# A change to a kernel

A Trainium2 kernel in raw Bass for eight cores. Each change is traced through the code before it is run; then its result is given, and at the end why.

## The inputs

From the reference program:

~~~python
D_MODEL = 1024
BATCH = 16
SEQ = 256
DEPTH = 2
DEC_BATCH = 8
DEC_SEQ = 2048
GRID_W = 64
CHUNK = 64
H_A = 4
DK_A = 128
DV_A = 128
D_A = H_A * DV_A
H_B = 4
DK_B = 128
DV_B = 128
D_B = H_B * DV_B
D_MIX = D_A + D_B
D_FF = 2816
ROPE_BASE = 10000.0
EPS = 1e-6
GATE_FLOOR = 1e-12
IN_SIZES = [H_A * DK_A, H_A * DK_A, H_A * DK_A, D_A, D_A, H_B * DK_B, H_B * DK_B, D_B, D_B]
IN_OFFSETS = [int(v) for v in np.cumsum(IN_SIZES)[:-1]]
D_IN = int(sum(IN_SIZES))
def setup_inputs(seed: int = 0) -> dict:
    key = jax.random.key(seed)
    ks = jax.random.split(key, 20)
    nrm = lambda k, shape, s: jax.random.normal(k, shape, jnp.float32) * s
    base_logit = jnp.log(2.0 ** (5.0 + jnp.arange(H_B, dtype=jnp.float32)) - 1.0)
    return {
        "x_prompt": nrm(ks[0], (BATCH, SEQ, D_MODEL), 1.0),
        "x_sample": nrm(ks[1], (DEC_BATCH, DEC_SEQ, D_MODEL), 1.0),
        "state_hgrn": nrm(ks[2], (DEC_BATCH, DEPTH, 2, H_A, DK_A, DV_A), 0.5),
        "state_ret": nrm(ks[3], (DEC_BATCH, DEPTH, 2, H_B, DK_B, DV_B), 0.5),
        "c": nrm(ks[4], (DEC_BATCH, D_MODEL), 1.0),
        "c_ctx": nrm(ks[5], (D_MODEL,), 1.0),
        "ada_w": nrm(ks[6], (DEPTH, D_MODEL, 6 * D_MODEL), 0.5 * D_MODEL ** -0.5),
        "ada_b": nrm(ks[7], (DEPTH, 6 * D_MODEL), 0.02),
        "norm_mix": 1.0 + nrm(ks[8], (DEPTH, D_MODEL), 0.05),
        "norm_ffn": 1.0 + nrm(ks[9], (DEPTH, D_MODEL), 0.05),
        "w_in": nrm(ks[10], (DEPTH, D_MODEL, D_IN), D_MODEL ** -0.5),
        "hgrn_lb_logits": nrm(ks[11], (DEPTH, 2, H_A * DK_A), 1.0),
        "hgrn_norm": 1.0 + nrm(ks[12], (DEPTH, D_A), 0.05),
        "ret_decay_logit": base_logit[None, None, :] + nrm(ks[13], (DEPTH, 2, H_B), 0.1),
        "ret_norm": 1.0 + nrm(ks[14], (DEPTH, D_B), 0.05),
        "w_out": nrm(ks[15], (DEPTH, D_MIX, D_MODEL), D_MIX ** -0.5),
        "w_up": nrm(ks[16], (DEPTH, D_MODEL, 2 * D_FF), D_MODEL ** -0.5),
        "w_down": nrm(ks[17], (DEPTH, D_FF, D_MODEL), D_FF ** -0.5),
        "norm_final": 1.0 + nrm(ks[18], (D_MODEL,), 0.05),
    }
~~~

## The kernel

This version passes the check below. Parts that the changes do not touch are left out, as marked.

~~~python
import numpy as np
from contextlib import ExitStack
import concourse.bass as bass
import concourse.mybir as mybir
from concourse.bass_utils import run_bass_kernel_spmd
F32 = mybir.dt.float32
BF16 = mybir.dt.bfloat16
AF = mybir.ActivationFunctionType
ALU = mybir.AluOpType
AX = mybir.AxisListType
NCORES = 8
L = 2
D = 1024
KC = 8
# ... lines 15 to 17 left out
TB = 512
NBLK = 5
T = TB * NBLK
SEQP = 256
SEQS = 2048
# ... lines 23 to 31 left out
P_HN = 168
P_RN = 176
P_RD = 184
NPAR = 200
C_M64 = 0
# ... lines 37 to 59 left out
ORDER1 = ((4, 3, 2, 1, 0), (0, 1, 2, 3, 4))
ORDER2 = ((0, 1, 2, 3, 4), (4, 3, 2, 1, 0))
# ... lines 62 to 64 left out
W_H = 0
W_R = 16384
W_HV = 28672
W_RV = 32768
# ... lines 69 to 73 left out
    def wait_ge(self, sem, value):
        if value > self.passed.get(sem.name, 0):
            self.engine.wait_ge(sem, value)
            self.passed[sem.name] = value
# ... lines 78 to 88 left out
def item(j):
    n, i = divmod(j, 5)
    return n % 2, n // 2, i
class Slot:
    def __init__(self, t):
        self.proj, self.gate, self.first, self.second, self.out = (self.at(t - k) for k in (0, 1, 2, 6, 7))
        self.copy, self.end = self.at(t - 3), self.at(t - 8)
# ... lines 96 to 101 left out
        return []
    return [(0, 16 + i) if i < 32 else (1, i - 32) for i in (2 * t, 2 * t + 1)]
def slot_groups(l, t):
    w = Slot(t)
    g = []
    if w.proj is not None:
        kind, h, i = item(w.proj)
        rope = ORDER1[l][i] > 0
        if kind == 0:
            g += [(("zf", l, w.proj), "A"), (("zb", l, w.proj), "A")]
        else:
# ... lines 113 to 129 stand in the diff
        g += [(("v0", l, w.gate), by), (("v1", l, w.gate), by)]
    if w.out is not None:
        g.append((("ss", l, w.out), "A"))
    for la, j in ada_of(l, t):
        g.append((("ada", la, j), "D"))
    return g
def layer_steps(l):
    steps = []
    for t in range(44):
        steps.append(("slot", t))
        if l == 1 and t == 0:
            steps.append(("last_norm", 0))
    steps += [("slot", 44), ("out", 0), ("slot", 45), ("norm2", 0), ("up", 0, 0, 11), ("slot", 46),
              ("up", 0, 11, NFF), ("slot", 47)]
    for i in range(NBLK):
        if i > 0:
            steps.append(("up", i, 0, NFF))
# ... lines 147 to 169 left out
    C = Counts()
# ... lines 171 to 294 left out
    kind, h, i = item(s)
    return (l * 4 + h) * 4 + len([b for b in ORDER1[l][:i] if b > 0])
def build_program():
# ... lines 298 to 318 left out
    C, FREE = count_events()
    LOADS = ring_loads()
    es = ExitStack()
    with es:
# ... lines 323 to 329 left out
        RH = sb("rh_s", [128, 30720], BF16)
        Qm = [RH[:, d * T:(d + 1) * T] for d in range(2)]
        Km = [RH[:, (2 + d) * T:(3 + d) * T] for d in range(2)]
        Vh = RH[:, 10240:15360].rearrange("p (c k) -> p c k", k=256)
        R1h = RH[:, 15360:20480].rearrange("p (c k) -> p c k", k=128)
        def rhf(off, n):
            return RH[:, off:off + 2 * n].bitcast(F32)
        SG = [rhf(20480 + d * 4096, TB) for d in range(2)]
        LN = [rhf(20480 + d * 4096 + 1024, TB) for d in range(2)]
        BB = [rhf(20480 + d * 4096 + 2048, TB) for d in range(2)]
        EP = [rhf(20480 + d * 4096 + 3072, TB) for d in range(2)]
        QSB = [rhf(28672 + 1024 * i, TB) for i in range(2)]
        tab = rhf(22528, NTAB)
        tq, tk = RH[:, 20480:20992], RH[:, 20992:21504]
        aq, ak, bq, bk = SG[1], QSB[1], LN[0], LN[1]
        ring = RH[:, 0:NRING * RSLOT].rearrange("p (s k) -> p s k", k=RSLOT)
        act = RH[:, 11264:22528].rearrange("p (j t) -> p j t", t=TB)
        RR = sb("rr_s", [128, 16896], BF16)
        qr, kr = RR[:, 0:T], RR[:, T:2 * T]
        Vr = RR[:, 5120:10240].rearrange("p (c k) -> p c k", k=256)
        R1r = RR[:, 10240:12800].rearrange("p (c k) -> p c k", k=128)
        rw = RR[:, 12800:14848].rearrange("p (t k c) -> p t k c", t=2, c=128)
        rvw = RR[:, 14848:16896].rearrange("p (k c) -> p k c", c=256)
        xbuf = [RH[:, 22528:30720].bitcast(F32).rearrange("p (k t) -> p k t", t=TB)]
        xbuf += [RR[:, 8192 * i:8192 * i + 8192].bitcast(F32).rearrange("p (k t) -> p k t", t=TB) for i in range(2)]
        hw = sb("hw_s", [128, 3, KC, 128], BF16)
        hvw = sb("hvw_s", [128, KC, 256], BF16)
        gw = [sb("gw%d_s" % k, [128, KC, 128], BF16) for k in range(2)]
        KT = {2: sb("kt2_s", [128, 4, 128], BF16), 3: sb("kt3_s", [128, 4, 128], BF16)}
        US = {2: sb("u2_s", [128, 9 * 128], F32), 3: sb("u3_s", [128, 9 * 128], F32)}
        U = {k: US[k][:, :].rearrange("p (c k) -> p c k", k=128) for k in US}
        gate = [US[2][:, 0:TB], US[2][:, TB:2 * TB]]
# ... lines 362 to 367 left out
        sqh = sb("sqh_s", [128, TB], BF16)
        rsh = sb("rsh_s", [128, TB], F32)
        sgg = sb("sgg_s", [128, TB], F32)
        och = sb("och_s", [128, TB], BF16)
        ro = sb("ro_s", [128, 4096], BF16)
        rope = [ro[:, 2048 * i:2048 * i + 2048].bitcast(F32).rearrange("p (a t) -> p a t", a=2) for i in range(2)]
        oc = ro[:, :].rearrange("p (k t) -> p k t", t=TB)
# ... lines 375 to 381 left out
        par = sb("par_s", [128, NPAR], F32)
        cst = sb("cst_s", [128, NCST], F32)
        ident = sb("ident_bf", [128, 128], BF16)
        rmat = sb("rmat_bf", [128, 128], BF16)
# ... lines 386 to 395 left out
        mA = sb("mid_s", [128, 2, 40], F32)
        eA = sb("end_s", [128, 2, 43], F32)
# ... lines 398 to 402 left out
        pO = ps("pO", [128, 512], F32)
# ... lines 404 to 418 left out
        def cs(c0, n=128):
            return cst[:, c0:c0 + n]
# ... lines 421 to 426 left out
        def rev(ap):
            return ap[:, ::-1]
        def c3(ap):
            return ap.rearrange("p (c t) -> p c t", t=64)
# ... lines 431 to 448 left out
        def epos(c):
            return c + 1 if c < 8 else c + 2
# ... lines 451 to 474 left out
        prev_o = before([k[1] for k in C.of if k[0] == "o"])
        hgrn_items = [(l, j) for l in range(L) for j in range(NITEM) if item(j)[0] == 0]
        ret_items = [(l, j) for l in range(L) for j in range(NITEM) if item(j)[0] == 1]
        prev_hgrn, prev_ret = before(hgrn_items), before(ret_items)
# ... lines 479 to 500 left out
        def tensor_program(pe):
            pw = Waiter(pe)
# ... lines 503 to 508 left out
            def wait_bank(key):
                a, d = FREE[key]
                pw.wait_ge(s["pj_act"], a)
                pw.wait_ge(s["pj_dve"], d)
                return bank(key)
            def project(w, src, key, nk=KC):
                po = wait_bank(key)
                for kc in range(nk):
                    i = pe.matmul(po[:, :], lhsT=w[:, kc, :], rhs=src[:, kc, :], start=(kc == 0), stop=(kc == nk - 1))
                i.then_inc(s["pj_full"], 1)
            def ada(l, j, w):
                po = wait_bank(("ada", l, j))
# ... lines 521 to 530 left out
            def values(l, j):
# ... lines 532 to 535 left out
                for half in range(2):
                    key = ("v%d" % half, l, j)
                    po = wait_bank(key)
# ... lines 539 to 544 left out
            def transposes(l, j, stage):
                kind, h, i = item(j)
                d, b = stage_of(l, j, stage)
                key = ("t%d" % stage, l, j)
                j1 = j if stage == 2 else s1_item(l, j)
                if kind == 0:
                    pw.wait_ge(s["Km"], C("Km", (l, j1, d)))
                else:
                    pw.wait_ge(s["kr"], C("kr", (l, j1)))
                src = Km[d] if kind == 0 else kr
                wait_bank(key)
                for c in range(4):
                    m = pe.transpose(bank16(key)[:, c, :], src[:, b * TB + c * 128:b * TB + (c + 1) * 128], ident[:, :])
                m.then_inc(s["pj_full"], 1)
            def state_sums(l, j, stage):
                kind, h, i = item(j)
                d, b = stage_of(l, j, stage)
                v = (Vh if kind == 0 else Vr)[:, b * 4:b * 4 + 4, (h % 2) * 128:(h % 2) * 128 + 128]
                pw.wait_ge(s["pj_act"], C("pj_act", ("t%d" % stage, l, j)))
                if kind == 1 and b > 0:
                    pw.wait_ge(s["pj_dve"], C("pj_dve", vkey(l, j, b, 1)))
                else:
                    pw.wait_ge(s["pj_act"], C("pj_act", vkey(l, j, b, 1)))
                if kind == 1 and b == 0:
                    v = Vp[:, :, (h % 2) * 128:(h % 2) * 128 + 128]
                if (l, j, stage) in prev_chain:
                    pw.wait_ge(s["ch"], C("ch", prev_chain[(l, j, stage)]))
                for c in range(n_chunks(kind)):
                    if kind == 0:
                        q, p0 = c // 2, 64 * (c % 2)
                        m = pe.matmul(pchunk(c), lhsT=KT[stage][p0:p0 + 64, q, :], rhs=v[p0:p0 + 64, q, :],
                                      start=True, stop=True)
                    else:
                        m = pe.matmul(pchunk(c), lhsT=KT[stage][:, c, :], rhs=v[:, c, :], start=True, stop=True)
                m.then_inc(s["p%d" % stage], 1)
            def scores(l, j):
# ... lines 581 to 583 left out
                if kind == 1:
                    pw.wait_ge(s["kr"], C("kr", (l, j1)))
                    pw.wait_ge(s["qr"], C("qr", (l, j1)))
                    po = wait_bank(("a", l, j))
# ... lines 588 to 597 left out
                for d in range(2):
                    for c in range(4):
# ... lines 600 to 605 left out
                        for g in range(2):
                            e0 = 64 * g + 32 - late
# ... lines 608 to 611 left out
            def outputs(l, j):
                kind, h, i = item(j)
                b = ORDER2[l][i]
                d1 = FIRST_DIR[l]
                v = (Vh if kind == 0 else Vr)[:, b * 4:b * 4 + 4, (h % 2) * 128:(h % 2) * 128 + 128]
                if (l, j) in prev_o:
                    pw.wait_ge(s["oc"], C("oc", prev_o[(l, j)]))
                if kind == 0:
                    pw.wait_ge(s["am"], C("am", (l, j, 1)))
                else:
                    pw.wait_ge(s["pj_dve"], C("pj_dve", ("a", l, j)))
                    pw.wait_ge(s["qd"], C("qd", (l, j, 1)))
                    pw.wait_ge(s["pj_dve"], C("pj_dve", vkey(l, j, b, 1)))
                pw.wait_ge(s["R2"], C("R2", (l, s1_item(l, j))))
                for c in range(4):
                    for d in range(2 if kind == 0 else 1):
                        pe.matmul(pO[:, c * 128:(c + 1) * 128], lhsT=v[:, c, :], rhs=Am[d][:, c, :],
                                  start=(c == 0 and d == 0), stop=False)
                n = n_chunks(kind)
                w = TB // n
                R1 = (R1h if kind == 0 else R1r)[:, b * n:(b + 1) * n, :]
                for stage, d in ((2, d1), (3, 1 - d1)):
                    if stage == 3:
                        pw.wait_ge(s["R3"], C("R3", (l, j)))
                    for c in range(n):
                        R = R1 if stage == 2 else R3
                        q = blk(Qm[d], b) if kind == 0 else Qd[d]
                        m = pe.matmul(pO[:, c * w:(c + 1) * w], lhsT=R[:, c if d == 0 else n - 1 - c, :],
                                      rhs=q[:, c * w:(c + 1) * w], start=False, stop=(stage == 3 and c == n - 1))
                m.then_inc(s["o"], 1)
            def slot(l, t):
                w = Slot(t)
                if w.proj is not None:
                    j = w.proj
                    kind, h, i = item(j)
                    b = ORDER1[l][i]
                    hb = hT[:, :, b * TB:(b + 1) * TB]
                    if t < 5:
                        pw.wait_ge(s["h"], C("h", (("n1", 0, i) if l == 0 else ("nn", 0, i), KC - 1)))
                    if kind == 0:
                        pw.wait_ge(hw_in, 16 * (l * 4 + h + 1))
                        project(hw[:, 1, :, :], hb, ("zf", l, j))
                        project(hw[:, 2, :, :], hb, ("zb", l, j))
                    else:
                        pw.wait_ge(rw_in, 16 * (l * 4 + h + 1))
                        project(rw[:, 0, :, :], hb, ("q", l, j))
# ... lines 658 to 692 stand in the diff
            pw.wait_ge(setup_dve, 11)
            pw.wait_ge(ada_first, 16)
            for j in range(16):
                ada(0, j, adf[:, j, :, :])
            for i in range(NBLK):
                for kc in range(KC):
                    square_sum(("n1", 0, i), kc)
            for l in range(L):
                for st in layer_steps(l):
                    if st[0] == "slot":
                        slot(l, st[1])
                    elif st[0] == "out":
                        i = st[1]
                        pw.wait_ge(oc_in, 16 * (l * NBLK + i + 1))
                        for f in range(KC):
                            if f % 2 == 0:
                                w = next_load()
                            project(w_tile(w, f % 2), oc, ("out", l, i, f))
# ... lines 711 to 715 left out
                    elif st[0] == "up":
                        i, j0, j1 = st[1:]
                        b = ORDER2[l][i]
                        pw.wait_ge(s["h"], C("h", (("n2", l, i), KC - 1)))
                        hb = hT[:, :, b * TB:(b + 1) * TB]
                        for j in range(j0, j1):
                            w = next_load()
                            project(w_tile(w, 0), hb, ("gate", l, i, j))
# ... lines 724 to 741 left out
        def scalar_program(ac):
# ... lines 743 to 749 left out
            def full(key):
                aw.wait_ge(s["pj_full"], C("pj_full", key))
                return bank(key)
# ... lines 753 to 795 left out
            def keys_out(l, j, stage):
                kind, h, i = item(j)
                d, b = stage_of(l, j, stage)
                key = ("t%d" % stage, l, j)
                full(key)
                if (l, j) in prev_p[stage]:
                    p = prev_p[stage][(l, j)]
                    aw.wait_ge(s["p%d" % stage], C("p%d" % stage, p))
                if stage == 2 and j == 0:
                    aw.wait_ge(s["nmm"], C("nmm", (("n1", 0, 4) if l == 0 else ("nn", 0, 4), KC - 1)))
                if kind == 1:
                    aw.wait_ge(tables, 32 * (l + 1))
                copy_out(key, KT[stage][:, :, :], bank16(key)[:, :, :],
                         None if kind == 0 else sm(O_KCOL + gcols(l, d, h)))
            def values_out(l, j):
# ... lines 811 to 815 left out
                for half in range(2):
                    dst = Vh[:, b * 4 + 2 * half:b * 4 + 2 * half + 2, :] if kind == 0 else Vp[:, 2 * half:2 * half + 2, :]
                    pv = full(("v%d" % half, l, j))
                    ac.activation(out=dst, in_=pv[:, :].rearrange("p (c k) -> p c k", k=256), func=AF.Copy).then_inc(s["pj_act"], 1)
            def stage_states(l, j, stage):
# ... lines 821 to 826 left out
                if kind == 0:
                    e = eA[:, d, 4:9:4] if d == 0 else eA[:, d, 5:0:-4]
                    aw.wait_ge(s["end"], C("end", (l, j if stage == 2 else s1_item(l, j), d)))
# ... lines 830 to 834 left out
                else:
                    mine(ac.activation(out=so[stage][:, 0, :], in_=fin[0], func=AF.Copy))
                    ac.activation(out=so[stage][:, 1, :], in_=fin[1], func=AF.Copy).then_inc(s["so%d" % stage], 1)
                after_mine()
            def slot(l, t):
                w = Slot(t)
                if w.proj is not None:
                    j = w.proj
                    kind, h, i = item(j)
                    b = ORDER1[l][i]
                    if l == 1 and t == 0:
                        aw.wait_ge(s["x_out0"], 32)
                    p = prev_hgrn.get((l, j))
                    if kind == 0:
                        for d, g in enumerate(("zf", "zb")):
                            pz = full((g, l, j))
                            if p is not None:
                                aw.wait_ge(s["k"], C("k", p + (d,)))
                            if t % 5 == 0:
                                aw.wait_ge(s["qr"], s_before("qr", l, j))
                            ac.activation(out=SG[d], in_=pz[:, :], func=AF.Sigmoid).then_inc(s["pj_act"], 1)
                    else:
                        if t % 5 == 0:
                            aw.wait_ge(s["k"], C("k", (l, j - 1, 1)))
                        elif ORDER1[l][i - 1] > 0:
                            aw.wait_ge(s["pj_full"], C("pj_full", ("rq", l, j - 1)))
                        else:
                            aw.wait_ge(s["qr"], C("qr", (l, j - 1)))
                        for g, tmp in (("q", tq), ("k", tk)):
# ... lines 864 to 869 stand in the diff
                        aw.wait_ge(s["Qm"], C("Qm", prev_hgrn[p] + (1,)))
# ... lines 871 to 880 stand in the diff
                    ac.activation(out=sgg[:, :], in_=pg[:, :], func=AF.Sigmoid).then_inc(s["pj_act"], 1)
                if w.proj is not None and kind == 0:
                    for d in range(2):
                        o_ = gcols(l, d, h)
                        aw.wait_ge(s["cl"], C("cl", (l, j, d)))
                        if p is not None:
# ... lines 887 to 892 stand in the diff
                        aw.wait_ge(s["dd"], C("dd", k + (d,)))
                        aw.wait_ge(masked, 12 * (l + 1))
                        if k in prev_hgrn:
                            aw.wait_ge(s["Qm"], C("Qm", prev_hgrn[k] + (d,)))
                        ac.activation(out=EP[d], in_=BB[d], func=AF.Exp).then_inc(s["ep"], 1)
                        aw.wait_ge(s["end"], C("end", k + (d,)))
                        aw.wait_ge(s["ep"], C("ep", k + (d,)))
                        ac.activation(out=BB[d], in_=BB[d], func=AF.Exp, scale=-1.0).then_inc(s["en"], 1)
                for stage in (2, 3):
                    jx = w.dec[stage]
# ... lines 903 to 910 stand in the diff
                        values_out(l, w.gate)
                if w.out is not None:
                    ps4 = full(("ss", l, w.out))
                    if p4 is not None:
                        aw.wait_ge(s["w"], C("w", p4))
                    ac.activation(out=rsh[:, :], in_=ps4[:, :], func=AF.Ln, bias=EPS, scale=1.0).then_inc(s["pj_act"], 1)
                    aw.wait_ge(s["pj_act"], C("pj_act", ("ss", l, w.out)))
                    ac.activation(out=rsh[:, :], in_=rsh[:, :], func=AF.Exp, scale=-0.5).then_inc(s["rs"], 1)
                for stage, jx in ((3, w.second), (2, w.first)):
                    if jx is not None and stage_of(l, jx, stage)[1] == 0:
# ... lines 921 to 923 left out
            def decay_tables(l):
                aw.wait_ge(tab_in, 16 * (l + 1))
                if l > 0:
                    aw.wait_ge(s["pj_dve"], C("pj_dve", ("a", l - 1, NITEM - 1)))
                    aw.wait_ge(s["qd"], C("qd", (l - 1, NITEM - 1, 1)))
                    aw.wait_ge(s["R3"], C("R3", (l - 1, NITEM - 1)))
                for h in range(H):
                    lf, lb = sm(O_LGAM + gcols(l, 0, h)), sm(O_LGAM + gcols(l, 1, h))
                    ac.activation(out=Dm[:, h, :], in_=tb(A_DP), func=AF.Exp, scale=lf, bias=LN_KSCALE).then_inc(tables, 1)
                    ac.activation(out=US[3][:, 512 + 128 * h:640 + 128 * h], in_=tb(A_DN), func=AF.Exp, scale=lb,
                                  bias=LN_KSCALE).then_inc(tables, 1)
                    ac.activation(out=gq[:, 0, h, :], in_=tb(A_TP1), func=AF.Exp, scale=lf).then_inc(tables, 1)
                    ac.activation(out=gq[:, 1, h, :], in_=rev(tb(A_TP1)), func=AF.Exp, scale=lb).then_inc(tables, 1)
# ... lines 937 to 943 left out
            ac.activation(out=sm(O_SC, 16), in_=par[:, P_COND:P_COND + 16], func=AF.Silu).then_inc(setup_act, 1)
            aw.wait_ge(setup_dve, 2)
            ac.activation(out=sm(O_LB + 8, 8), in_=sm(O_LB + 8, 8), func=AF.Sigmoid).then_inc(setup_act, 1)
            mine(ac.activation(out=sm(O_LGAM, 16), in_=par[:, P_RD:P_RD + 16], func=AF.Sigmoid))
            after_mine()
            ac.activation(out=sm(O_LGAM, 16), in_=sm(O_LGAM, 16), func=AF.Ln).then_inc(setup_act, 1)
# ... lines 950 to 959 left out
            for l in range(L):
                for st in layer_steps(l):
# ... lines 962 to 970 left out
                    elif st[0] == "up":
                        i, j0, j1 = st[1:]
                        for j in range(j0, j1):
# ... lines 974 to 977 left out
                            pg = full(("gate", l, i, j))
# ... lines 979 to 1001 left out
        def vector_program(ve):
# ... lines 1003 to 1009 left out
            def full(key):
                vw.wait_ge(s["pj_full"], C("pj_full", key))
                return bank(key)
# ... lines 1013 to 1045 left out
            def chain(l, j, stage):
# ... lines 1047 to 1090 left out
                if kind == 1 and prompt:
                    mine(ve.tensor_reduce(out=um[stage][:, :], in_=u[:, 0:4, :], axis=AX.X, op=ALU.add))
                    after_mine()
                    ve.tensor_scalar(out=um[stage][:, :], in0=um[stage][:, :], scalar1=1.0 / 128.0, scalar2=None,
                                     op0=ALU.mult).then_inc(s["um%d" % stage], 1)
            def centred_values(l, j):
# ... lines 1097 to 1104 left out
                for half in range(2):
                    key = ("v%d" % half, l, j)
                    pv = full(key).rearrange("p (c k) -> p c k", k=128)
                    if b == 0:
                        vw.wait_ge(s["pj_act"], C("pj_act", key))
                    if key in prev_v:
                        vw.wait_ge(s["pj_dve"], C("pj_dve", prev_v[key]))
# ... lines 1112 to 1114 left out
                    ve.scalar_tensor_tensor(out=dst.rearrange("p (c k) -> p c k", k=128),
                                            in0=vm[:, half, :].unsqueeze(2).to_broadcast([128, 4, 128]), scalar=-1.0 / 128.0,
                                            in1=pv, op0=ALU.mult, op1=ALU.add).then_inc(s["pj_dve"], 1)
            def decay_sums(l, j, stage):
                d, b = stage_of(l, j, stage)
                j1 = j if stage == 2 else s1_item(l, j)
                e0 = epos(8 * b)
                vw.wait_ge(s["mid"], C("mid", (l, j1, d)))
                vw.wait_ge(s["end"], C("end", (l, j1, d)))
                if d != FIRST_DIR[l]:
                    vw.wait_ge(s["end"], C("end", (l, j - j % 5 + 4, 1)))
                p = prev_hgrn.get(prev_hgrn.get((l, j)))
                if p is not None:
                    vw.wait_ge(s["ch"], C("ch", p + (stage,)))
                    vw.wait_ge(s["R%d" % stage], C("R%d" % stage, p))
                m = mA[:, d, 8 * b:8 * b + 8]
# ... lines 1131 to 1176 stand in the diff
                    b = ORDER1[l][i]
                    rope_now = kind == 1 and b > 0
                    if rope_now:
                        rn = rope_number(l, j)
                        rb = rope[rn % 2]
                        vw.wait_ge(s["rope_in%d" % (rn % 2)], 16 * C("rope_in%d" % (rn % 2), (l, j)))
                        n = kept.index((l, j))
                        if n > 0:
                            vw.wait_ge(s["qr"], n)
                        for g, dst in (("q", aq), ("k", ak)):
                            pb = full((g, l, j))
                            vw.wait_ge(s["pj_act"], C("pj_act", (g, l, j)))
                            ve.tensor_tensor(out=dst, in0=pb[:, :], in1=rb[:, 0, :], op=ALU.mult).then_inc(s["pj_dve"], 1)
                if w.proj is not None and kind == 0:
# ... lines 1191 to 1208 stand in the diff
                    o = head_outputs_before(l, jg)
                    if o is not None:
                        vw.wait_ge(s["o"], C("o", o))
                    vw.wait_ge(s["pj_dve"], C("pj_dve", ("q", l, jg)))
# ... lines 1213 to 1224 stand in the diff
                if po3 is not None:
                    vw.wait_ge(s["o"], C("o", po3))
                if kind3 == 0:
                    vw.wait_ge(s["at"], C("at", (l, j)))
                    for d in range(2):
                        ve.tensor_tensor(out=Am[d][:, :, :], in0=pA[d][:, :, :],
                                         in1=cs(C_HF if d == 0 else C_HB).unsqueeze(1).to_broadcast([128, 4, 128]),
                                         op=ALU.mult).then_inc(s["am"], 1)
                else:
                    pa = full(("a", l, j))
                    vw.wait_ge(masked, 12 * (l + 1))
                    ve.tensor_tensor(out=Am[0][:, :, :], in0=pa[:, :].rearrange("p (c t) -> p c t", t=128),
                                     in1=Dm[:, h3, :].unsqueeze(1).to_broadcast([128, 4, 128]),
                                     op=ALU.mult).then_inc(s["pj_dve"], 1)
            def residual(key, l, c, comp):
                i, f = key[2:]
                x = xbuf[x_buffer(l, i)][:, f, :]
                po = full(key)
                ve.scalar_tensor_tensor(out=x, in0=po[:, :], scalar=modcol(l, c, comp, f), in1=x, op0=ALU.mult,
                                        op1=ALU.add).then_inc(s["pj_dve"], 1)
            def decay_masks(l):
                vw.wait_ge(tables, 32 * (l + 1))
                for h in range(H):
                    t2 = US[3][:, 512 + 128 * h:640 + 128 * h]
                    ve.tensor_tensor(out=Dm[:, h, :], in0=Dm[:, h, :], in1=tb(A_TF), op=ALU.mult).then_inc(masked, 1)
                    ve.tensor_tensor(out=t2, in0=t2, in1=tb(A_TB), op=ALU.mult).then_inc(masked, 1)
                    vw.wait_ge(masked, 12 * l + 3 * h + 2)
                    ve.tensor_tensor(out=Dm[:, h, :], in0=Dm[:, h, :], in1=t2, op=ALU.add).then_inc(masked, 1)
# ... lines 1253 to 1257 left out
            ve.tensor_tensor(out=sm(O_LB + 8, 8), in0=par[:, P_LB + 8:P_LB + 16], in1=par[:, P_LB:P_LB + 8],
                             op=ALU.subtract).then_inc(setup_dve, 1)
            vw.wait_ge(mat_in, 16)
            ve.tensor_copy(out=ident[:, :], in_=mats[:, 0:128]).then_inc(setup_dve, 1)
            ve.tensor_copy(out=rmat[:, :], in_=mats[:, 128:256]).then_inc(setup_dve, 1)
# ... lines 1263 to 1331 left out
        def gpsimd_program(po):
# ... lines 1333 to 1338 left out
            def load_hgrn(l, h):
                src = win_d[l, :, W_H + h * 4096:W_H + h * 4096 + 3072]
                po.dma_start(out=hw[:, :, :, :], in_=src.rearrange("p (t k c) -> p t k c", t=3, c=128)).then_inc(hw_in, 16)
            def load_hgrn_values(l, m):
                src = win_d[l, :, W_HV + m * 2048:W_HV + m * 2048 + 2048]
                po.dma_start(out=hvw[:, :, :], in_=src.rearrange("p (k c) -> p k c", c=256)).then_inc(hvw_in, 16)
            def load_ret(l, h):
                src = win_d[l, :, W_R + h * 3072:W_R + h * 3072 + 2048]
                po.dma_start(out=rw, in_=src.rearrange("p (t k c) -> p t k c", t=2, c=128)).then_inc(rw_in, 16)
            def load_ret_values(l, m):
                src = win_d[l, :, W_RV + m * 2048:W_RV + m * 2048 + 2048]
                po.dma_start(out=rvw, in_=src.rearrange("p (k c) -> p k c", c=256)).then_inc(rvw_in, 16)
            def load_gate(l, kind, h):
                c0 = W_H + h * 4096 + 3072 if kind == 0 else W_R + h * 3072 + 2048
                src = win_d[l, :, c0:c0 + 1024].rearrange("p (k c) -> p k c", c=128)
                po.dma_start(out=gw[kind][:, :, :], in_=src).then_inc(gw_in[kind], 16)
            def slot_loads(l, t):
                h, r = divmod(t, 10)
                ln, hn = (l, h + 1) if h < 3 else (l + 1, 0)
# ... lines 1358 to 1393 left out
            def load_ada(l, t):
# ... lines 1395 to 1397 left out
                if t > 0:
                    gw_.wait_ge(s["pj_full"], C("pj_full", ("ada",) + ada_of(l, t - 1)[1]))
# ... lines 1400 to 1402 left out
                src = adaw_d[la, :, j:j + 2, :].rearrange("p t (k c) -> p t k c", c=128)
                po.dma_start(out=adr, in_=src).then_inc(ada_in, 16)
            def state_copies(l, j, stage):
# ... lines 1406 to 1416 left out
                else:
                    if (l, j) in prev_o:
                        gw_.wait_ge(s["o"], C("o", prev_o[(l, j)]))
                    dst = R3[:, 0:n, :]
                if kind == 0:
                    m = po.tensor_tensor(out=dst, in0=U[stage][:, 0:8, :],
                                         in1=dec(stage, j).unsqueeze(2).to_broadcast([128, 8, 128]), op=ALU.mult)
                elif b == 0:
                    gw_.wait_ge(s["um%d" % stage], C("um%d" % stage, (l, j)))
                    m = po.tensor_tensor(out=dst, in0=U[stage][:, 0:4, :],
                                         in1=um[stage][:, :].unsqueeze(2).to_broadcast([128, 4, 128]), op=ALU.subtract)
                else:
                    m = po.tensor_copy(out=dst, in_=U[stage][:, 0:4, :])
                m.then_inc(s["R%d" % stage], 1)
            def slot(l, t):
                w = Slot(t)
                slot_loads(l, t)
                if w.gate is not None and item(w.gate)[0] == 1:
                    jg = w.gate
                    b = ORDER1[l][jg % 5]
                    o = head_outputs_before(l, jg)
                    if o is not None:
                        gw_.wait_ge(s["o"], C("o", o))
                    if l == 1:
                        gw_.wait_ge(s["x_out1"], 32)
                    for g, x, y, tmp, dst in (("k", ak, bk, tk, kr), ("q", aq, bq, tq, qr)):
                        if b > 0:
                            gw_.wait_ge(s["pj_dve"], C("pj_dve", ("r" + g, l, jg)))
                            m = po.tensor_tensor(out=blk(dst, b), in0=x, in1=y, op=ALU.add)
                        else:
                            gw_.wait_ge(s["pj_act"], C("pj_act", (g, l, jg)))
                            m = po.tensor_copy(out=blk(dst, b), in_=tmp)
                        m.then_inc(s[g + "r"], 1)
                if w.copy is not None:
                    state_copies(l, w.copy, 2)
                if w.proj is not None and item(w.proj)[0] == 0:
                    j = w.proj
                    h = item(j)[1]
                    for d in range(2):
                        gw_.wait_ge(s["pj_act"], C("pj_act", (("zf", "zb")[d], l, j)))
                        po.tensor_scalar(out=SG[d], in0=SG[d], scalar1=1.0, scalar2=sm(O_THR + gcols(l, d, h)), op0=ALU.min,
# ... lines 1458 to 1462 left out
                if w.gate is not None and item(w.gate)[0] == 0:
                    jg = w.gate
# ... lines 1465 to 1468 left out
                    for d in range(2):
                        gw_.wait_ge(s["k"], C("k", (l, jg, d)))
                        gw_.wait_ge(s["en"], C("en", (l, jg, d)))
                        po.tensor_tensor(out=blk(Km[d], b), in0=KK[d], in1=BB[d], op=ALU.mult).then_inc(s["Km"], 1)
                if w.proj is not None and item(w.proj)[0] == 0:
                    for d in range(2):
                        o_ = gcols(l, d, h)
                        gw_.wait_ge(s["ln"], C("ln", (l, j, d)))
# ... lines 1477 to 1518 left out
        def sync_program(sp):
            sw = Waiter(sp)
            issued = [0]
            def load():
# ... lines 1523 to 1530 left out
                if kind == "dn":
                    dst, src = slot_.rearrange("p (t k) -> p t k", k=1408), wdn_b[l, :, t0:t0 + 2, :]
                else:
                    w_b = {"out": wout_b, "up": wup_b}[kind]
                    dst = slot_[:, 0:n * 1024].rearrange("p (t k) -> p t k", k=1024)
                    src = w_b[l, :, t0:t0 + n, :]
# ... lines 1537 to 1551 left out
            def load_state(l, stage, n):
# ... lines 1553 to 1557 left out
                if c > 1:
                    lp, jp = [k[1] for k in C.of if k[0] == "s0_in%d" % stage][c - 2]
# ... lines 1560 to 1572 left out
            def load_x(l, i):
                n = x_buffer(l, i)
                if l < 0:
                    if i >= 2:
                        sw.wait_ge(s["nt"], C("nt", (("n1", 0, i - 2), KC - 1)))
                    b, src = ORDER1[0][i], xT_d
                else:
                    b, src = ORDER2[l][i], (xT_d if l == 0 else x_d)
# ... lines 1581 to 1677 left out
def _consts():
# ... lines 1679 to 1705 left out
    rope = np.zeros((128, 2, SEQS), np.float32)
    for dd in range(128):
        p = rows if dd < 64 else cols
        ang = (p * inv[dd % 32]).astype(np.float32)
        rope[dd, 0] = np.cos(ang)
        rope[dd, 1] = np.sin(ang)
# ... lines 1712 to 1722 left out
_CACHE = {}
def kernel(x_prompt, x_sample, state_hgrn, state_ret, c, c_ctx, ada_w, ada_b, norm_mix, norm_ffn, w_in,
# ... lines 1725 to 1733 left out
    cst, tabs, mats, rope = _CACHE["cst"]
# ... lines 1735 to 1745 left out
    for i in range(NCORES):
# ... lines 1747 to 1749 left out
        par = np.zeros((128, NPAR), np.float32)
# ... lines 1751 to 1792 left out
~~~

## The check

Each version is built for the chip and then run in the instruction-level simulator with its race detector on. The run must end, and the outputs must be finite and agree with the reference within bounds. A version can fail by a data race, a semaphore race, a deadlock, NaN or inf, wrong values, a read of memory that it has not written, or a refusal by the build. The simulator fills memory that was never written with NaN and refuses most reads of bytes that still belong to an earlier tile.

## Change 1, to the kernel above

~~~diff
--- before.py
+++ after.py
@@ -113,17 +113,16 @@
             g += [(("q", l, w.proj), "AD" if rope else "A"), (("k", l, w.proj), "AD" if rope else "A")]
     if w.second is not None:
         g.append((("t3", l, w.second), "A"))
-    if w.proj is not None:
-        if kind == 0:
-            g.append((("q", l, w.proj), "AD"))
-        elif rope:
-            g += [(("rk", l, w.proj), "D"), (("rq", l, w.proj), "D")]
+    if w.first is not None:
+        g.append((("t2", l, w.first), "A"))
+    if w.proj is not None and kind == 0:
+        g.append((("q", l, w.proj), "AD"))
     if w.out is not None:
         g.append((("g", l, w.out), "AD"))
+    if w.proj is not None and kind == 1 and rope:
+        g += [(("rk", l, w.proj), "D"), (("rq", l, w.proj), "D")]
     if w.second is not None and item(w.second)[0] == 1:
         g.append((("a", l, w.second), "D"))
-    if w.first is not None:
-        g.append((("t2", l, w.first), "A"))
     if w.gate is not None and item(w.gate)[1] % 2 == 0:
         kind, h, i = item(w.gate)
         by = "A" if kind == 0 else "D" if ORDER1[l][i] > 0 else "AD"
@@ -658,35 +657,33 @@
                         project(rw[:, 1, :, :], hb, ("k", l, j))
                 if w.second is not None:
                     transposes(l, w.second, 3)
-                if w.proj is not None:
-                    if kind == 0:
-                        project(hw[:, 0, :, :], hb, ("q", l, j))
-                if w.out is not None:
-                    outputs(l, w.out)
-                if w.proj is not None and kind == 1 and b > 0:
-                    for g, src in (("k", tk), ("q", tq)):
-                            pw.wait_ge(s["pj_act"], C("pj_act", (g, l, j)))
-                            po = wait_bank(("r" + g, l, j))
-                            pe.matmul(po[:, :], lhsT=rmat[:, :], rhs=src, start=True, stop=True).then_inc(s["pj_full"], 1)
-                if w.second is not None:
-                    state_sums(l, w.second, 3)
+                if w.first is not None:
+                    transposes(l, w.first, 2)
+                if w.proj is not None and kind == 0:
+                    project(hw[:, 0, :, :], hb, ("q", l, j))
                 if w.out is not None:
                     k4, h4, i4 = item(w.out)
                     b4 = ORDER2[l][i4]
                     pw.wait_ge(gw_in[k4], 16 * (l * 4 + h4 + 1))
                     project(gw[k4], hT[:, :, b4 * TB:(b4 + 1) * TB], ("g", l, w.out))
+                    outputs(l, w.out)
+                if w.proj is not None and kind == 1 and b > 0:
+                    for g, src in (("k", tk), ("q", tq)):
+                        pw.wait_ge(s["pj_act"], C("pj_act", (g, l, j)))
+                        po = wait_bank(("r" + g, l, j))
+                        pe.matmul(po[:, :], lhsT=rmat[:, :], rhs=src, start=True, stop=True).then_inc(s["pj_full"], 1)
+                if w.second is not None:
+                    state_sums(l, w.second, 3)
+                if w.first is not None:
+                    state_sums(l, w.first, 2)
                 if w.second is not None:
                     scores(l, w.second)
-                if w.first is not None:
-                    transposes(l, w.first, 2)
                 if w.gate is not None and item(w.gate)[1] % 2 == 0:
                     values(l, w.gate)
                 if w.out is not None:
                     pw.wait_ge(s["sqh"], C("sqh", (l, w.out)))
                     po = wait_bank(("ss", l, w.out))
                     pe.matmul(po[:, :], lhsT=ones128[:, :], rhs=sqh[:, :], start=True, stop=True).then_inc(s["pj_full"], 1)
-                if w.first is not None:
-                    state_sums(l, w.first, 2)
                 for n, (la, ja) in enumerate(ada_of(l, t)):
                     pw.wait_ge(ada_in, 16 * (t + 1))
                     ada(la, ja, adr[:, n, :, :])
@@ -864,6 +861,8 @@
                             copy_out((g, l, j), tmp)
                 if w.second is not None:
                     keys_out(l, w.second, 3)
+                if w.first is not None:
+                    keys_out(l, w.first, 2)
                 if w.proj is not None and kind == 0:
                     pq = full(("q", l, j))
                     if prev_hgrn.get(p) is not None:
@@ -871,10 +870,6 @@
                     ac.activation(out=QSB[j % 2], in_=pq[:, :], func=AF.Sigmoid).then_inc(s["pj_act"], 1)
                 if w.out is not None:
                     p4 = prev_o.get((l, w.out))
-                    aw.wait_ge(s["o"], C("o", (l, w.out)))
-                    if p4 is not None:
-                        aw.wait_ge(s["pj_full"], C("pj_full", ("ss",) + p4))
-                    ac.activation(out=sqh[:, :], in_=pO[:, :], func=AF.Square).then_inc(s["sqh"], 1)
                     pg = full(("g", l, w.out))
                     if p4 is not None:
                         aw.wait_ge(s["oc"], C("oc", p4))
@@ -887,6 +882,11 @@
                             aw.wait_ge(s["scan"], C("scan", p + (d,)))
                         ac.activation(out=LN[d], in_=SG[d], func=AF.Ln, scale=sm(O_OML + o_),
                                       bias=sm(O_LB + o_)).then_inc(s["ln"], 1)
+                if w.out is not None:
+                    aw.wait_ge(s["o"], C("o", (l, w.out)))
+                    if p4 is not None:
+                        aw.wait_ge(s["pj_full"], C("pj_full", ("ss",) + p4))
+                    ac.activation(out=sqh[:, :], in_=pO[:, :], func=AF.Square).then_inc(s["sqh"], 1)
                 if w.gate is not None and item(w.gate)[0] == 0:
                     k = (l, w.gate)
                     for d in range(2):
@@ -903,8 +903,6 @@
                     if jx is not None and item(jx)[0] == 0:
                         aw.wait_ge(s["ga%d" % stage], C("ga%d" % stage, (l, jx)))
                         ac.activation(out=dec(stage, jx), in_=dec(stage, jx), func=AF.Exp).then_inc(s["gx%d" % stage], 1)
-                if w.first is not None:
-                    keys_out(l, w.first, 2)
                 if w.gate is not None:
                     kv, hv, iv = item(w.gate)
                     if hv % 2 == 0 and (kv == 0 or ORDER1[l][iv] == 0):
@@ -1131,46 +1129,42 @@
                 e = eA[:, d, e0 - 1:e0 + 7] if d == 0 else eA[:, d, e0 + 1:e0 + 9]
                 ve.tensor_tensor(out=dec(stage, j), in0=m if d == 0 else rev(m), in1=e if d == 0 else rev(e),
                                  op=ALU.add).then_inc(s["ga%d" % stage], 1)
-            def gates(l, j):
+            def gates(l, j, d):
                 kind, h, i = item(j)
                 b = ORDER1[l][i]
-                for d in range(2):
-                    lnf, bb = (LN[d], BB[d]) if d == 0 else (rev(LN[d]), rev(BB[d]))
-                    k = (l, j, d)
-                    vw.wait_ge(s["ln"], C("ln", k))
-                    if (l, j) in prev_hgrn:
-                        vw.wait_ge(s["Km"], C("Km", prev_hgrn[(l, j)] + (d,)))
-                    ve.tensor_tensor_scan(out=bb, data0=cs(C_M64, 512), data1=lnf, initial=0.0, op0=ALU.mult,
-                                          op1=ALU.add).then_inc(s["scan"], 1)
-                    vw.wait_ge(s["scan"], C("scan", k))
-                    m = mA[:, d, 8 * b:8 * b + 8]
-                    ve.tensor_copy(out=m, in_=c3(BB[d])[:, :, 31 + d]).then_inc(s["mid"], 1)
-                    vw.wait_ge(s["mid"], C("mid", k))
-                    ve.tensor_tensor(out=c3(BB[d]), in0=c3(BB[d]), in1=m.unsqueeze(2).to_broadcast([128, 8, 64]),
-                                     op=ALU.subtract).then_inc(s["dd"], 1)
-                    vw.wait_ge(s["dd"], C("dd", k))
-                    e0 = epos(8 * b)
-                    lp, np_ = (l, j // 5 - 2) if j >= 10 else (l - 1, 6)
-                    if b == 0 and lp >= 0:
-                        vw.wait_ge(s["so2"], C("so2", (lp, 5 * np_ + ORDER1[lp].index(0))))
-                        vw.wait_ge(s["so3"], C("so3", (lp, 5 * np_ + ORDER2[lp].index(0))))
-                    ve.tensor_copy(out=eA[:, d, e0:e0 + 8], in_=c3(BB[d])[:, :, 63 - 63 * d]).then_inc(s["end"], 1)
+                lnf, bb = (LN[d], BB[d]) if d == 0 else (rev(LN[d]), rev(BB[d]))
+                k = (l, j, d)
+                vw.wait_ge(s["ln"], C("ln", k))
+                if (l, j) in prev_hgrn:
+                    vw.wait_ge(s["Km"], C("Km", prev_hgrn[(l, j)] + (d,)))
+                ve.tensor_tensor_scan(out=bb, data0=cs(C_M64, 512), data1=lnf, initial=0.0, op0=ALU.mult,
+                                      op1=ALU.add).then_inc(s["scan"], 1)
+                vw.wait_ge(s["scan"], C("scan", k))
+                m = mA[:, d, 8 * b:8 * b + 8]
+                ve.tensor_copy(out=m, in_=c3(BB[d])[:, :, 31 + d]).then_inc(s["mid"], 1)
+                vw.wait_ge(s["mid"], C("mid", k))
+                ve.tensor_tensor(out=c3(BB[d]), in0=c3(BB[d]), in1=m.unsqueeze(2).to_broadcast([128, 8, 64]),
+                                 op=ALU.subtract).then_inc(s["dd"], 1)
+                vw.wait_ge(s["dd"], C("dd", k))
+                e0 = epos(8 * b)
+                lp, np_ = (l, j // 5 - 2) if j >= 10 else (l - 1, 6)
+                if b == 0 and lp >= 0:
+                    vw.wait_ge(s["so2"], C("so2", (lp, 5 * np_ + ORDER1[lp].index(0))))
+                    vw.wait_ge(s["so3"], C("so3", (lp, 5 * np_ + ORDER2[lp].index(0))))
+                ve.tensor_copy(out=eA[:, d, e0:e0 + 8], in_=c3(BB[d])[:, :, 63 - 63 * d]).then_inc(s["end"], 1)
             def slot(l, t):
                 w = Slot(t)
-                if w.gate is not None and item(w.gate)[0] == 0:
-                    gates(l, w.gate)
+                hgrn_gate = w.gate is not None and item(w.gate)[0] == 0
+                if hgrn_gate:
+                    gates(l, w.gate, 0)
+                if w.end is not None:
+                    end(l, w.end)
+                if hgrn_gate:
+                    gates(l, w.gate, 1)
                 for stage in (2, 3):
                     jx = w.dec[stage]
                     if jx is not None and item(jx)[0] == 0:
                         decay_sums(l, jx, stage)
-                if w.end is not None:
-                    ke, he, ie = item(w.end)
-                    if (l, w.end) in prev_o:
-                        vw.wait_ge(s["oc_out"], 16 * C("oc_out", prev_o[(l, w.end)]))
-                    vw.wait_ge(s["w"], C("w", (l, w.end)))
-                    g0 = (P_HN if ke == 0 else P_RN) + l * 4 + he
-                    ve.scalar_tensor_tensor(out=och[:, :], in0=pO[:, :], scalar=par[:, g0:g0 + 1], in1=sgg[:, :],
-                                            op0=ALU.mult, op1=ALU.mult).then_inc(s["oc"], 1)
                 if w.proj is not None:
                     j = w.proj
                     kind, h, i = item(j)
@@ -1191,18 +1185,18 @@
                     pq = full(("q", l, j))
                     vw.wait_ge(s["pj_act"], C("pj_act", ("q", l, j)))
                     ve.tensor_tensor(out=QSB[j % 2], in0=pq[:, :], in1=QSB[j % 2], op=ALU.mult).then_inc(s["pj_dve"], 1)
-                elif w.proj is not None and rope_now:
+                if w.out is not None:
+                    pg = full(("g", l, w.out))
+                    vw.wait_ge(s["pj_act"], C("pj_act", ("g", l, w.out)))
+                    ve.tensor_tensor(out=sgg[:, :], in0=pg[:, :], in1=sgg[:, :], op=ALU.mult).then_inc(s["pj_dve"], 1)
+                if w.proj is not None and rope_now:
                     for g, dst in (("rk", bk), ("rq", bq)):
                         pb = full((g, l, j))
                         ve.tensor_tensor(out=dst, in0=pb[:, :], in1=rb[:, 1, :], op=ALU.mult).then_inc(s["pj_dve"], 1)
                 if w.second is not None:
                     chain(l, w.second, 3)
-                if w.out is not None:
-                    pg = full(("g", l, w.out))
-                    vw.wait_ge(s["pj_act"], C("pj_act", ("g", l, w.out)))
-                    ve.tensor_tensor(out=sgg[:, :], in0=pg[:, :], in1=sgg[:, :], op=ALU.mult).then_inc(s["pj_dve"], 1)
-                if w.second is not None:
-                    masks(l, w.second)
+                if w.first is not None:
+                    chain(l, w.first, 2)
                 if w.gate is not None and item(w.gate)[0] == 0:
                     jg = w.gate
                     bg = ORDER1[l][jg % 5]
@@ -1213,12 +1207,20 @@
                     for d in range(2):
                         vw.wait_ge(s["ep"], C("ep", (l, jg, d)))
                         ve.tensor_tensor(out=blk(Qm[d], bg), in0=QSB[jg % 2], in1=EP[d], op=ALU.mult).then_inc(s["Qm"], 1)
+                if w.second is not None:
+                    masks(l, w.second)
                 if w.gate is not None and item(w.gate)[0] == 1 and item(w.gate)[1] % 2 == 0:
                     centred_values(l, w.gate)
-                if w.first is not None:
-                    chain(l, w.first, 2)
                 for la, ja in ada_of(l, t):
                     ada(la, ja)
+            def end(l, j):
+                ke, he, ie = item(j)
+                if (l, j) in prev_o:
+                    vw.wait_ge(s["oc_out"], 16 * C("oc_out", prev_o[(l, j)]))
+                vw.wait_ge(s["w"], C("w", (l, j)))
+                g0 = (P_HN if ke == 0 else P_RN) + l * 4 + he
+                ve.scalar_tensor_tensor(out=och[:, :], in0=pO[:, :], scalar=par[:, g0:g0 + 1], in1=sgg[:, :],
+                                    op0=ALU.mult, op1=ALU.mult).then_inc(s["oc"], 1)
             def masks(l, j):
                 kind3, h3, i3 = item(j)
                 po3 = prev_o.get((l, j))
~~~

### Trace

1. Hunks in order, no judgement.
 - `slot_groups`: the PSUM rotation becomes zf/zb or q/k, t3, t2, hgrn q, g, rk/rq, a, v0/v1, ss, ada. This sets `FREE` and the `pj_full`, `pj_act` and `pj_dve` counts.
 - PE `slot`: `transposes(first,2)` moves up behind t3; the `g` projection moves ahead of `outputs`; `state_sums(first,2)` moves ahead of `scores`.
 - ACT: `keys_out(first,2)` moves up (KT[2], `pj_act`); the `Square` (pO, sqh, `sqh`) moves behind the LN activations.
 - DVE `gates` takes `d`; `end` becomes a function placed between the two directions (och, pO, sgg, `oc`).
 - DVE: the `g` multiply goes before rk/rq; `chain(first,2)` goes before Qm; `masks` goes after Qm.

2. Does each engine's order match the new group list? PE issues zf, zb (or q, k), t3, t2, q, g, rk, rq, a, v0, v1, ss, ada: the same. ACT evicts zf/zb or q/k, t3, t2, q, g, v, ss: the same order for `pj_act`. DVE increments `pj_dve` for q/k, hgrn q, g, rk, rq, a, v, ada: the same. The `kind == 0` test in `slot_groups` stands before the later `kind, h, i = item(w.gate)`, so it still means the projected item. This closes.

3. Names: `p4` is set in the first ACT `w.out` block and read in the second under the same condition; LN uses `p`. `rope_now` is set whenever `w.proj is not None`. `end` is defined after `slot` but before any call, being a nested function of the same scope. The order d=0 then d=1 for `scan`, `mid`, `dd` and `end` stays.

4. Data for the early t2. In slot t, `first` is t-2. `transposes` waits on `Km` or `kr` of t-2, and the pool writes those with `w.gate`, in slot t-1. `keys_out` waits on `p2` of an earlier item before KT[2] is overwritten. `state_sums` waits on `("t2", ...)`, on the values and on `prev_chain`; within a slot the chains still run 3, then 2. No hazard appears in the data.

5. sgg and pO under the new order. The g sigmoid waits `oc` of `p4`, which `end` increments on DVE earlier in the same slot. `end` waits on `w`. `Square` waits on `o` before it reads pO, and `outputs` waits on `oc` of the previous item before it writes pO. Both closings hold.

6. Now the waits that PE must clear before `outputs`. Formerly, for a ret projection, PE issued q, k, t3, then `outputs`. Now it issues q, k, t3, t2, g, then `outputs`. Each of these calls `wait_bank`, which waits on both `pj_act` and `pj_dve` for the earlier user of its bank. Can t2 or g need something that itself needs `outputs`?

7. Take l=0, t=16. `Slot(16)`: proj 16, gate 15, first 14, second 10, out 9. `item(16)`: n=3, kind 1, h 1, i 1; `ORDER1[0][1]` is 3, so rope applies. `item(15)` is i=0, b=4, kind 1. `item(9)` is n=1, the last item of the previous ret head.

8. Pool, slot 16: apart from `slot_loads`, the first work is the ret gate. It reads `o = head_outputs_before(l, jg)` and does `gw_.wait_ge(s["o"], C("o", o))` before its `tensor_tensor` of ak+bk and aq+bq, which increments `kr` and `qr`. The body of `head_outputs_before` is left out. Its name and use guard a buffer block that the previous same-kind head still uses. By block, b=4 stands at position 4 of `ORDER2[0]`, which is item 5·1+4 = 9. By whole head, the last output is item 9 as well. Both readings give 9, whose `outputs` is issued in slot 16 itself. So `qr` of item 15 comes only after PE's `outputs(0, 9)`.

9. DVE, slot 16: for the projected item, `n = kept.index((l, j))` and `vw.wait_ge(s["qr"], n)` precede `tensor_tensor(out=dst, in0=pb ...)` into aq and ak, which increments `pj_dve` for q and k. `kept` is defined in left-out lines. If it lists the ret items in `qr` order, item 16 has index 6 (5 to 9, then 15), so the wait includes item 15. The buffers ask for the same: aq (`SG[1]`) and ak (`QSB[1]`) are single, and the pool still has to read item 15's values from them. Hence the q and k groups of slot 16, marked "AD", are not freed on the DVE side until `qr` of 15.

10. How many banks rotate? The declarations are mostly left out. The skill's page "PSUM — Partial Sum Buffer" gives 8 banks of 2 KiB per partition. pO is [128,512] fp32, 2048 bytes, one bank. `pchunk(c)` takes 8 chunks of 128 fp32, 4096 bytes, two banks. `pA[d]`, two of [128,4,128] fp32, takes two more, being outside the group list and guarded by `at`. If these are distinct, three are left for the groups.

11. Rotation with three banks in slot 16: q in x, k in y, t3 in z, t2 in x, g in y. `transposes(0, 14, 2)` calls `wait_bank(("t2", 0, 14))`, which waits for the q group, `pj_dve` part included. With four banks, t2 is free of q, but g returns to q's bank and waits for the same event; `outputs` stands behind g too. Only a fifth rotating bank would miss q, and the shapes in step 10 leave no room for it without aliasing.

12. Follow the loop. PE at t2 (or g) waits on DVE's q multiply of item 16. DVE waits on `qr` of item 15. The pool waits on `o` of item 9. The increment `m.then_inc(s["o"], 1)` is in `outputs(0, 9)`, later in the same PE program. The wait sits in PE's in-order instruction stream, so nothing passes it. Could ACT break the loop? It copies q and k to tq and tk on `pj_full` of `("rq", l, 15)`, from slot 15, and that supplies only the `pj_act` part. The loop stays closed.

13. Was the loop open before? Formerly t3 was the third group and `outputs` came directly after it, so neither q's nor k's bank was reused before `o` was incremented. The rk group then waited on q, after `outputs` had been issued. So the old order had no such edge, and the new position of t2 and g creates it.

14. Remaining places. hgrn gates at i=0 make DVE's Qm wait on the same slot's `o`, but Qm is behind the q and g multiplies, and PE's groups before `outputs` do not need Qm. `masks` after `chain(2)` needs `p2`, which PE now issues before `scores`. ACT's LN before `Square` needs `cl` from the pool; where an hgrn item is projected with an hgrn gate, no `o` wait stands in the pool's ret branch. These close on the printed lines.

15. Weighing: group order, counts and data hazards hold. The fault found is the four-engine wait cycle at a ret head's second item, first at l=0, t=16, independent of timing. It rests on unprinted `head_outputs_before`, `kept` and the bank count, each of which the printed shapes and buffers point to in one direction. Forecast: the run stops there with PE, DVE and pool waiting on each other.

Verdict before the run: it deadlocks (chance of passing: 12 in 100).

### Result

The version deadlocked.

~~~text
DeadlockException: Deadlock detected!
simulate(): machine quiescent with 5 timeline(s) still parked — deadlock:
  Core 0: PE waits for DVE, DVE waits for PL, PL waits for PE.
  Core 0: PE is stuck at I-2139 (EventSemaphore, just before kernel.py:556): s_pj_dve (Sem131) is 102 and must be >= 103. DVE I-23288 (TensorTensor, kernel.py:1183) would add 1, but comes 3 instructions after I-23285, where DVE is stuck; 701 more instructions would add to it.
  Core 0: DVE is stuck at I-23285 (EventSemaphore, just before kernel.py:1183): s_qr (Sem134) is 5 and must be >= 6. PL I-29401 (TensorTensor, kernel.py:1447) would add 1, but comes 4 instructions after I-29397, where PL is stuck; 34 more instructions would add to it.
  Core 0: PL is stuck at I-29397 (EventSemaphore, just before kernel.py:1447): s_o (Sem125) is 9 and must be >= 10. PE I-2168 (Matmult, kernel.py:638) would add 1, but comes 29 instructions after I-2139, where PE is stuck; 70 more instructions would add to it.
  Core 0: SP is stuck at I-30867 (EventSemaphore, just before kernel.py:1573): s_so3 (Sem142) is 2 and must be >= 3. ACT I-18347 (Activation, kernel.py:830) would add 1, but comes 20 instructions after I-18327, where ACT is stuck; 13 more instructions would add to it.
  Core 0: ACT is stuck at I-18327 (EventSemaphore, just before kernel.py:790): s_pj_full (Sem132) is 170 and must be >= 171. PE I-2143 (Matmult, kernel.py:556) would add 1, but comes 4 instructions after I-2139, where PE is stuck; 1229 more instructions would add to it.
~~~

## Trying a fix

Steps 11 and 12 found this loop: PE at I-2139 needs s_pj_dve 103 for t2, DVE at I-23285 needs s_qr 6, PL at I-29397 needs s_o 10. A repair must issue `outputs` before any group reusing q's or k's bank.

~~~diff
--- before.py
+++ after.py
@@ -658,4 +658,6 @@
                 if w.second is not None:
                     transposes(l, w.second, 3)
+                if w.out is not None:
+                    outputs(l, w.out)
                 if w.first is not None:
                     transposes(l, w.first, 2)
@@ -667,5 +669,4 @@
                     pw.wait_ge(gw_in[k4], 16 * (l * 4 + h4 + 1))
                     project(gw[k4], hT[:, :, b4 * TB:(b4 + 1) * TB], ("g", l, w.out))
-                    outputs(l, w.out)
                 if w.proj is not None and kind == 1 and b > 0:
                     for g, src in (("k", tk), ("q", tq)):
~~~

`outputs` writes only pO, so the group order and its counts stay. It now stands before t2, hgrn q and g, behind three groups whose banks earlier slots free; `o` therefore releases the pool, then `qr`, then q's bank. Its own waits, `oc` included, come from `end`, from the pool's stage-2 copy (`R2`) or from earlier slots. The risk is a second fault among unprinted waits, behind the moved chains, masks or `Square`; this weighs little against the printed order. Chance of passing: 85 in 100.

The patched version passed the check.

The run confirms that the loop is gone and no second fault shows; the patched version was not run on a chip. The patch cures the fault. It gives up the places of t2 and `g` ahead of `outputs`, in hgrn slots too, and there it also puts `outputs` ahead of the hgrn q projection, which preceded it before the change. The try's "A repair must issue `outputs` before" is too strong: second copies of the ret scratch buffers could cut DVE's `qr` wait. The `R3` wait's source rests on left-out pool lines.

## Why change 1 failed

The rule: a PSUM group placed ahead of an increment may not wait for a bank whose release needs that increment. It comes from the code's waits and program order. Before the change, `outputs` came ahead of any group that reused q's or k's bank, so the same `qr` and `o` waits closed no loop. A chip would also hang: the debugging-hangs page of the Trainium skill lists unsatisfiable semaphore waits; not run.

The trace in hindsight. The forecast was right. Step 12 decided it, joining PE's bank wait, DVE's `qr` and Pool's `o`; the message reports the same three edges. Step 15 is false in "the four-engine wait cycle": step 12 and the message give three, PE, DVE and Pool.

Steps 8, 9 and 10 rested on the left-out `head_outputs_before`, `kept` and bank declarations. The result bears out the wait values drawn from the first two. A stall at t2 waiting on q agrees with three rotating banks, step 11's first case. Step 14 leans on unprinted pool lines; the pass shows no further loop in the patched order, where `outputs` comes earlier, and does not settle that step for the order of change 1.

To carry over. When PSUM groups are moved ahead of an instruction that increments a semaphore, follow each moved group's bank wait through the engine that frees the bank, including its single-copy scratch buffers, and see whether that chain needs the increment now issued later.
